# A change to a kernel

A Trainium2 kernel in raw Bass. Each change is traced through the code before it is run; then its result is given, and at the end why.

## The inputs

From the reference program:

~~~python
D_MODEL = 1024
BATCH = 1
SEQ = 2048
DEPTH = 1
DEC_BATCH = 1
DEC_SEQ = 32
PAST_LEN = 512
CHUNK = 64
WINDOW = 128
BAND_CHUNKS = WINDOW // CHUNK
CACHE_WIN = min(WINDOW, PAST_LEN)
HEAD_DIM = 64
N_Q_HEADS = 8
N_KV_HEADS = 2
GQA_GROUP = N_Q_HEADS // N_KV_HEADS
ATT_WIDTH = N_Q_HEADS * HEAD_DIM
KV_WIDTH = N_KV_HEADS * HEAD_DIM
ATT_SCALE = HEAD_DIM ** -0.5
RWKV_HEADS = 8
RWKV_HEAD = 64
RWKV_WIDTH = RWKV_HEADS * RWKV_HEAD
DECAY_LORA = 64
AAA_LORA = 64
GATE_LORA = 128
SHIFT_WIDTH = 3 * RWKV_WIDTH + DECAY_LORA + AAA_LORA + GATE_LORA
SHIFT_SPLITS = (RWKV_WIDTH, 2 * RWKV_WIDTH, 3 * RWKV_WIDTH,
                3 * RWKV_WIDTH + DECAY_LORA, 3 * RWKV_WIDTH + DECAY_LORA + AAA_LORA)
N_BRANCH = 2
GATE_WIDTH = N_BRANCH * D_MODEL
OFF_K = ATT_WIDTH
OFF_V = OFF_K + KV_WIDTH
OFF_RW = OFF_V + KV_WIDTH
OFF_GATE = OFF_RW + SHIFT_WIDTH
IN_WIDTH = OFF_GATE + GATE_WIDTH
D_FF = ((8 * D_MODEL + 3 * 256 - 1) // (3 * 256)) * 256
RMS_EPS = 1e-6
def setup_inputs(seed: int = 0) -> dict:
    key = jax.random.key(seed)
    ks = jax.random.split(key, 32)
    f32 = jnp.float32
    L = DEPTH
    nrm = lambda k, shape, scale: jax.random.normal(k, shape, f32) * scale
    return {
        'x_prompt': nrm(ks[0], (BATCH, SEQ, D_MODEL), 1.0),
        'x_sample': nrm(ks[1], (DEC_BATCH, DEC_SEQ, D_MODEL), 1.0),
        'cache_attn_k': nrm(ks[2], (L, DEC_BATCH, CACHE_WIN, N_KV_HEADS, HEAD_DIM), 1.0),
        'cache_attn_v': nrm(ks[3], (L, DEC_BATCH, CACHE_WIN, N_KV_HEADS, HEAD_DIM), 1.0),
        'state_rwkv': nrm(ks[4], (L, DEC_BATCH, RWKV_HEADS, RWKV_HEAD, RWKV_HEAD), 0.5),
        'state_shift': nrm(ks[5], (L, DEC_BATCH, 1, SHIFT_WIDTH), 1.0),
        'norm1_g': 1.0 + nrm(ks[6], (L, D_MODEL), 0.1),
        'w_in': nrm(ks[7], (L, D_MODEL, IN_WIDTH), D_MODEL ** -0.5),
        'attn_sinks': nrm(ks[8], (L, N_Q_HEADS), 1.0),
        'mu_shift': jax.random.uniform(ks[9], (L, SHIFT_WIDTH), f32),
        'w0': -1.0 + nrm(ks[10], (L, RWKV_WIDTH), 0.5),
        'w2': nrm(ks[11], (L, DECAY_LORA, RWKV_WIDTH), 0.5 * DECAY_LORA ** -0.5),
        'a0': nrm(ks[12], (L, RWKV_WIDTH), 0.1),
        'a2': nrm(ks[13], (L, AAA_LORA, RWKV_WIDTH), 0.5 * AAA_LORA ** -0.5),
        'g2': nrm(ks[14], (L, GATE_LORA, RWKV_WIDTH), GATE_LORA ** -0.5),
        'k_k': 1.0 + nrm(ks[15], (L, RWKV_WIDTH), 0.1),
        'k_a': 1.0 + nrm(ks[16], (L, RWKV_WIDTH), 0.1),
        'r_k': nrm(ks[17], (L, RWKV_HEADS, RWKV_HEAD), 0.1),
        'lnx_g': 1.0 + nrm(ks[18], (L, RWKV_WIDTH), 0.1),
        'lnx_b': nrm(ks[19], (L, RWKV_WIDTH), 0.02),
        'w_branch': nrm(ks[20], (L, N_BRANCH, ATT_WIDTH, D_MODEL), ATT_WIDTH ** -0.5),
        'w_out': nrm(ks[21], (L, D_MODEL, D_MODEL), D_MODEL ** -0.5),
        'norm2_g': 1.0 + nrm(ks[22], (L, D_MODEL), 0.1),
        'w_ffn_gate': nrm(ks[23], (L, D_MODEL, D_FF), D_MODEL ** -0.5),
        'w_ffn_up': nrm(ks[24], (L, D_MODEL, D_FF), D_MODEL ** -0.5),
        'w_ffn_down': nrm(ks[25], (L, D_FF, D_MODEL), D_FF ** -0.5),
        'final_norm_g': 1.0 + nrm(ks[26], (D_MODEL,), 0.1),
    }
def setup_inputs(seed=0):
    import zlib
    import numpy as np
    out = dict(_drawn_inputs(seed))
    spreads = {}
    factors = {'attn_sinks': 8.0, 'lnx_b': 8.0}
    for name, (base, spread) in spreads.items():
        noise = np.random.default_rng([zlib.crc32(name.encode()), seed]).standard_normal(out[name].shape)
        drawn = base * np.exp(spread * noise) if base else spread * noise
        out[name] = __import__('jax').numpy.asarray(drawn.astype(out[name].dtype))
    for name, factor in factors.items():
        out[name] = (out[name] * factor).astype(out[name].dtype)
    return out
~~~

## The kernel

This version passes the check below. Parts that the changes do not touch are left out, as marked.

~~~python
from contextlib import ExitStack
import concourse.bass as bass
from concourse import mybir
F32 = mybir.dt.float32
F32R = mybir.dt.float32r
ALU = mybir.AluOpType
ACT = mybir.ActivationFunctionType
AX = mybir.AxisListType.X
D = 1024
CH = 64
NSAMP = 32
KD = D // 128
# ... lines 13 to 18 left out
BT = 512
NB = 4
MT = BT + NSAMP
# ... lines 22 to 24 left out
PW = BT + CH
# ... lines 26 to 33 left out
SCALE = 64 ** -0.5
EXPM05 = 0.6065306597126334
LN2 = 0.6931471805599453
RMS_EPS = 1e-6
# ... lines 38 to 44 stand in the diff
def tokens(b):
    own = [(slice(0, BT), slice(CH + b * BT, CH + b * BT + BT))]
    return own + [(slice(BT, MT), slice(0, NSAMP))] if b == NB - 1 else own
def down_order(g, first):
# ... lines 49 to 70 left out
        self.quanta, self.tiles, self.units, self.start, self.by = [], [], [], {}, {}
# ... lines 72 to 118 left out
        self.by[stage, b, i] = t
# ... lines 120 to 157 left out
        for first in range(0, KD, per):
# ... lines 159 to 175 left out
def steps(engine, first, sample):
    chs = (0,) if sample else (0, 1)
    def each(*names):
        return [f"{n}{c}" for c in chs for n in names]
    def by(*names):
# ... lines 181 to 189 stand in the diff
            s += [f"{n}0"] + ([] if sample else [f"{n}E1", f"{n}O1"])
            if n in ("pt3", "dt"):
                s += ["svE0", "svO0"] if n == "pt3" else ["svE1", "svO1"] * (not sample)
        return s
# ... lines 194 to 205 stand in the diff
        return ["rwl"]
    if engine == "T2":
        return each("q0", "o1", "sa", "ds", "o2") + ["mean", "var"]
    s = ["s", "vt", "z", "a", "kn", "ptr", "pv", "x", "bo"]
    return s + by("lm", "s1_", "s2_", "s3_") + ["xv0"] + by("s4_", "tok", "s5_") + ["xv1"] * (not sample) + by("s6_", "s7_", "s8_", "lv") + ["g"]
# ... lines 211 to 213 left out
        self.sample, self.first = g == NB * NPAIR, g == 0
        self.chs = (0,) if self.sample else (0, 1)
# ... lines 216 to 221 left out
        self.before = before
        self.when = {}
    def at(self, engine, name):
        return self.base[engine] + (self.names[engine].index(name) + 1)
# ... lines 226 to 229 left out
    def t(self, visit, part=0.0):
        a, z = self.when[visit]
        return a + part * (z - a)
# ... lines 233 to 245 left out
        own = [p for p in pairs if p.b == b]
# ... lines 247 to 250 left out
        for p, after in zip(own, own[1:] + [None]):
# ... lines 252 to 256 left out
        at, open_ = start, {}
# ... lines 258 to 268 left out
def run(*streams):
# ... lines 270 to 274 left out
    while heads:
        head = min(heads, key=lambda x: x[0:2])
# ... lines 277 to 288 left out
def hybrid_layer(nc, x, w, col, mats, loras, kv_cache, st_in, shift_in,
# ... lines 290 to 296 left out
    with ExitStack() as ctx:
        def sem(name):
            return ctx.enter_context(nc.semaphore(name))
# ... lines 300 to 305 left out
        def place(name, shape, at, dt=F32):
            return nc.alloc_sbuf_tensor_at(name, shape, dt, offset=at)
        def new(name, shape, dt=F32):
            at = cursor[0]
            cursor[0] += size(shape)
            return place(name, shape, at, dt)
# ... lines 312 to 320 left out
        fh, fl = planes("fh", 4, at_r4), planes("fl", 4, at_r4 + 16 * MT)
# ... lines 322 to 329 left out
        ath = place("ath", [128, 4, PW], at_q, F32R)
        rwh, atl, rwl = rw_planes("rwh", 0), rw_planes("atl", 4), rw_planes("rwl", 8)
# ... lines 332 to 334 left out
        wh = [new(f"wh{i}", [128, WP], F32R) for i in range(4)]
        wl = [new(f"wl{i}", [128, WP], F32R) for i in range(4)]
        e1, acc, accn, rs = (new(n, [128, MT]) for n in ("e1", "acc", "accn", "rs"))
        cst = new("cst", [128, NCOL])
# ... lines 339 to 345 stand in the diff
        vmask = new("vmask", [128, CH])
        st = new("st", [128, 4, CH])
        pcol = new("pcol", [128, 8])
        sinks = new("sinks", [128, 2, 4])
        mxs = new("mxs", [128, 3, 8])
        at_s = cursor[0]
        kk, zz, aa, bon, cc, pp, ip, kt = (new(n, [128, 4, 128]) for n in "kk_ zz_ aa_ bon cc_ pp_ ip_ kt_".split())
# ... lines 353 to 358 left out
        at_y = cursor[0]
        yd, yo, xd, pt, zl = ([new(f"{n}{c}", [128, 4, CH]) for c in range(2)] for n in ("yd", "yo", "xd", "pt", "zl"))
        assert cursor[0] <= nc.sbuf_usable_end, cursor[0]
        xy = [place(f"xy{c}", [128, 2, 4, CH], at_s + (0, 5)[c] * 2048) for c in range(2)]
        xy4 = [place(f"xyb{c}", [128, 2, 4, CH], at_s + (4, 1)[c] * 2048) for c in range(2)]
        ptb = place("ptb", [128, 4, CH], at_s + 2 * 2048)
        pts = [[pt[0]] * 6, [ptb, pt[1]] * 3]
        sm = place("sm", [128, 2, 4, 128], at_lm - 4096)
# ... lines 367 to 372 stand in the diff
        at_b = at_m + 2 * KD * 4 * MT
        gb = [place(f"gb{i}", [128, 2, BT], at_b + i * 4096) for i in range(2)]
        gb3 = [place(f"gbl{i}", [128, 2, MT], at_b + i * 8 * MT) for i in range(2)]
        nsum, nrs, nt0 = (place(n, [128, MT], at_b + 8192 + i * 4 * MT) for i, n in enumerate(("nsum", "nrs", "nt0")))
# ... lines 377 to 379 left out
        PS = ctx.enter_context(nc.psum_tensor("PS", [128, 8, 512], F32))
        ini, ld, cst_ld = sem("ini"), sem("ld"), sem("cst_ld")
        w_ld = [sem(f"w_ld{i}") for i in range(2)]
        kept_ld, kept_st = ([sem(f"{n}{i}") for i in range(4)] for n in ("kept_ld", "kept_st"))
        hi_done, lo_done = sem("hi_done"), sem("lo_done")
        dense = sem("dense_quanta")
        evac = {"V": sem("dve_evac"), "A": sem("act_evac")}
        xs_a, fix, lmu, lor, gp1, lead_kv = (sem(n) for n in ("xs_act", "xs_first", "lead_mu", "lora_in", "gate_in", "lead_kv"))
        xin_ld = [sem(f"xin_ld{k}") for k in range(KD)]
        xres_ld = [sem(f"xres_ld{k}") for k in range(KD)]
        y_st = [sem(f"y_st{k}") for k in range(KD)]
        y_done = sem("y_done")
        g_st = [sem(f"g_st{k}") for k in range(KD)]
        g_ld = [sem(f"g_ld{i}") for i in range(2)]
        m_sum, m_hi, m_lo = sem("m_sum"), sem("m_hi"), sem("m_lo")
        f_e, f_acc, f_hi, f_lo = sem("f_e"), sem("f_acc"), sem("f_hi"), sem("f_lo")
        f_t = sem("f_tanh")
        h_t, h_hi, h_lo = sem("h_t"), sem("h_hi"), sem("h_lo")
        raw_hi, raw_lo, raw_p, f_s, f_v = sem("raw_hi"), sem("raw_lo"), sem("raw_p"), sem("f_scaled"), sem("f_prod")
        n1_sq, n1_add, n1_ms, n1_rs = sem("n1_sq"), sem("n1_add"), sem("n1_ms"), sem("n1_rs")
# ... lines 400 to 407 stand in the diff
            return plan.by[stage, b, i]
        def freed(t):
            e, n = plan.freed[t.n]
# ... lines 411 to 468 left out
                    return tile("W", b - 1, k).last + {"rawhi": 2.4, "sq": 3.4, "rawlo": 3.6, "add": 4.6}[part]
# ... lines 470 to 483 left out
                    return tile("W", b, k).last + {"sq": 2.4, "add": 3.7}[part]
# ... lines 485 to 493 left out
        def _(sp):
# ... lines 495 to 552 left out
                        t = tile("G", b, i)
# ... lines 554 to 572 left out
            def y_out():
# ... lines 574 to 579 left out
                first = CH + (NB - 1) * BT
# ... lines 581 to 586 left out
            def small():
                yield -100.0
                sp.dma_start(cst[:], col).then_inc(cst_ld, 16)
                for k in range(KD):
# ... lines 591 to 597 stand in the diff
                    sp.dma_start(sinks[half_rows(1 - par), 1, :], col[half_rows(par), cols]).then_inc(ld, 16)
                sp.dma_start(lora[:], loras).then_inc(ld, 16)
                sp.dma_start(kvp[:, :, KS:KS + CH], kv_cache[:, :, CH:2 * CH]).then_inc(ld, 16)
                sp.dma_start(shin[:], shift_in.rearrange("p a w -> p (a w)")).then_inc(ld, 16)
                sp.dma_start(kv_s[:, :, 0:128 - NSAMP], kv_cache[:, :, NSAMP:128]).then_inc(s_out, 16)
                t = tile("A", NB - 1, NRW + 5)
# ... lines 604 to 611 left out
                sp.wait_ge(V2, p.at("V2", "st21"))
# ... lines 613 to 615 left out
                sp.wait_ge(T2, p.at("T2", "o21"))
# ... lines 617 to 619 left out
                sp.wait_ge(V2, p.at("V2", "st20"))
# ... lines 621 to 626 left out
        def _(pe):
            def product():
                for n, (t, p, k) in enumerate(plan.quanta):
                    yield float(n)
                    piece, first = 2 * (n // KD) + p // 4, n == t.q[0]
# ... lines 632 to 638 left out
                    if first and t.n >= 3:
                        pe.wait_ge(*freed(plan.tiles[t.n - 3]))
                        for before in plan.tiles[t.n - 2:t.n]:
                            if before.spread != t.spread:
                                pe.wait_ge(*freed(before))
# ... lines 644 to 656 left out
                    elif t.stage == "Ba":
                        mv = (ath, atl)
                        if t.i == 0 and first:
                            pe.wait_ge(V2, last_pair(b).all("V2"))
                            pe.wait_ge(A2, last_pair(b).all("A2"))
# ... lines 662 to 669 left out
                    else:
                        mv = (fh[b], fl[b])
                        s = t.i // KD
                        if t.stage != "Fd1" and n < tile(t.stage, b, s * KD).q[0] + KD:
                            pe.wait_ge(f_lo, NFF * b + sum(GROUPS[:s]) + k + 1)
# ... lines 675 to 687 left out
            def norms1():
                for u, b in enumerate(USES):
                    yield n1_tag(b, 0, "ms")
                    if b == 0:
                        pe.wait_ge(ld, LDALL)
# ... lines 693 to 697 left out
            def norms2():
                for m, (what, b) in enumerate(SUMS):
# ... lines 700 to 703 left out
                        pe.wait_ge(n1_rs, 2 * len(USES))
                    if what[1:]:
                        pe.matmul(PS[:, 6 + int(what[1]), 0:HT], mat[:, M_ONE], accn[:, share(what, b)],
# ... lines 707 to 712 stand in the diff
                    mm = pe.matmul(PS[dst(c, par), bank_, col_ + CH * j:col_ + CH * j + CH],
                                   lhs(r, j, par), rhs(r, j, par), start=True, stop=True)
                return mm
            def of(t):
# ... lines 717 to 719 left out
            def own(c, par):
                return half_rows(par)
# ... lines 722 to 731 left out
            def front(pr):
                step = Order(pr, "T")
                W, n, b, prev = pr.w, pr.n, pr.b, pr.before
                def flat(t):
                    return t[:].rearrange("p a w -> p (a w)")[:, 0:4 * W]
# ... lines 737 to 739 left out
                if prev:
                    pe.wait_ge(V, prev.all("V"))
                    pe.wait_ge(A, prev.at("A", "gc"))
                pe.wait_ge(*freed(tile("A", b, NRW + 5)))
                if b == NB - 1:
                    pe.wait_ge(*freed(tile("G", b, 2 * KD - 1)))
# ... lines 746 to 752 left out
                mm.then_inc(Tn, 1)
# ... lines 754 to 756 left out
                mm.then_inc(Tn, 1)
# ... lines 758 to 762 left out
                pe.wait_ge(A, pr.at("A", "vt"))
# ... lines 764 to 766 left out
                    a = low_rank(3, slice(64, 128), 0, 12, j)
                step("z")
                z.then_inc(Tn, 1)
# ... lines 770 to 778 stand in the diff
                for c in pr.chs:
                    for j in range(4):
                        mm = pe.transpose(PS[:, 3 + c, 128 * j:128 * j + 128], sm[:, c, j, :], mat[:, M_ID])
                step("ptr")
                mm.then_inc(Tn, 1)
                yield pr.t("PV")
                pe.wait_ge(A, pr.at("A", f"ptr{pr.chs[-1]}"))
# ... lines 786 to 791 left out
                mm.then_inc(Tn, 1)
                pe.wait_ge(V, pr.at("V", "btO"))
                if prev:
                    pe.wait_ge(V2, prev.at("V2", "oc"))
                for j in range(4):
                    for c in pr.chs:
                        mm = tiles(c, own, home, 3 + 3 * c, 0, lambda r, j, par: ra[r, j * n + c, 1, :],
                                   lambda r, j, par: bkk[r, j * n + c, par ^ c, :], j)
# ... lines 800 to 808 stand in the diff
                                   lambda r, j, par: mat[r, M_ID, r], j)
                    step(f"xv{c}")
                    mm.then_inc(Tn, 1)
                yield pr.t("LM")
                pe.wait_ge(V, pr.at("V", "bv"))
                pe.wait_ge(A, pr.at("A", "ath"))
                if prev:
                    pe.wait_ge(V2, prev.at("V2", "oc"))
                    pe.wait_ge(A2, prev.at("A2", "v1"))
                for c in pr.chs:
# ... lines 819 to 825 left out
                    mm.then_inc(Tn, 1)
# ... lines 827 to 831 left out
                for j in range(4):
                    for c in pr.chs:
                        mm = tiles(c, home, own, 5 + 2 * c, 256, of(xd[c]), of(yd[c]), j)
                        if j == 3:
                            step(f"s1_{c}")
                            mm.then_inc(Tn, 1)
                yield pr.t("S2")
                for c in pr.chs:
                    pe.wait_ge(V, pr.at("V", f"lmE{c}"))
                    pe.wait_ge(A, pr.at("A", f"xy2{c}"))
                    if c == 0:
                        pe.wait_ge(G, pr.at("G", "pt10"))
# ... lines 844 to 849 left out
                for j in range(4):
                    for c in pr.chs:
                        mm = tiles(c, own, home, 5 + 2 * c, 0, part(xy[c], 0), of(pts[c][0]), j)
                        if j == 3:
                            step(f"s2_{c}")
                            mm.then_inc(Tn, 1)
                yield pr.t("S3")
                for c in pr.chs:
                    pe.wait_ge(V, pr.at("V", "pt2" + last(c)))
                    pe.wait_ge(A, pr.at("A", f"xy4{c}"))
# ... lines 860 to 933 left out
                for j in range(4):
                    for c in pr.chs:
                        mm = tiles(c, away, own, 5 + 2 * c, 0, lambda r, j, par: lm[c][r, par, j, CH:128],
                                   lambda r, j, par: sv[c][r, j, par, :], j)
                        if j == 3:
                            step(f"lv{c}")
                            mm.then_inc(Tn, 1)
# ... lines 941 to 944 left out
                mm.then_inc(Tn, 1)
                step.end()
            def tail(pr):
                step = Order(pr, "T2")
                W, n, prev = pr.w, pr.n, pr.before
                def flat(t):
                    return t[:].rearrange("p a w -> p (a w)")[:, 0:4 * W]
                b0_, b1_ = 6, 7
                for c in pr.chs:
                    yield pr.t(f"Q{c}")
                    if c:
                        pe.wait_ge(V2, pr.at("V2", "oO0"))
                    elif pr.sample:
                        pe.wait_ge(st_ld, 16)
                    elif prev:
                        pe.wait_ge(V2, prev.at("V2", "st21"))
# ... lines 961 to 963 left out
                    pe.wait_ge(A, pr.at("A", f"zl{pr.chs[-1]}"))
                    for j in range(4):
                        first = tiles(c, own, home, b1_, 0, lambda r, j, par: ra[r, j * n + c, 1, :], of(st), j)
                        mm = tiles(c, own, away, b0_, 0, of(st), lambda r, j, par: ra[r, j * n + c, 0, :], j)
                    step(f"q0{c}")
                    first.then_inc(T2, 1)
                    step(f"o1{c}")
                    mm.then_inc(T2, 1)
                    yield pr.t(f"SA{c}")
                    pe.wait_ge(V2, pr.at("V2", "xO1" if c else "x0"))
# ... lines 974 to 976 left out
                    mm.then_inc(T2, 1)
                    yield pr.t(f"DO{c}")
                    pe.wait_ge(V2, pr.at("V2", f"saO{c}"))
# ... lines 980 to 984 left out
                    mm.then_inc(T2, 1)
                    pe.wait_ge(A2, pr.at("A2", f"o1{c}"))
                    for j in range(4):
                        for par in range(2):
                            mm = pe.matmul(PS[half_rows(1 - par), b0_, CH * j:CH * j + CH], sv[c][:, j, par, :],
                                           lm[c][:, par, j, 0:CH], start=True, stop=True)
# ... lines 991 to 1003 stand in the diff
        def _(act):
            loaded = [None]
            def table(name):
# ... lines 1007 to 1013 left out
            def rounding():
                for h in (2 * u + i for u in plan.fresh for i in range(2)):
# ... lines 1016 to 1023 left out
                    act.activation(wh[h % 4][:], src, ACT.Copy).then_inc(hi_done, 1)
            def shifted():
                for b in range(NB):
                    for i in range(NRW):
                        t = tile("A", b, i)
# ... lines 1029 to 1037 left out
                        act.activation(view(rw[:, i, 0:T], b), product_, ACT.Copy, scale=omu[:, i:i + 1]).then_inc(xs_a, 1)
                        if b >= 2 and i == 0:
                            act.wait_ge(lmu, b - 1)
                        act.activation(lead[b % 2][:, i:i + 1], last, ACT.Copy).then_inc(xs_a, 1)
                        if b == NB - 1:
                            act.activation(shs[:, i:i + 1], PS[:, bank(t) + 1, HT - 1:HT], ACT.Copy).then_inc(xs_a, 1)
                    yield tile("A", b, NRW - 1).last + 4.2
                    act.wait_ge(*freed(tile("A", b, NRW - 1)))
# ... lines 1046 to 1053 left out
                        t = tile("G", b, i)
# ... lines 1055 to 1069 left out
            def ffn():
                for b in range(NB):
                    T = width(b)
                    for j in range(NFF):
# ... lines 1074 to 1092 left out
                        act.activation(fh[b][:, k, 0:T], acc[:, 0:T], ACT.Copy).then_inc(f_hi, 1)
                        if b == NB - 1 and j == NFF - 1:
                            log_table()
            def raw_first():
                for k in range(KD):
                    yield n1_tag(0, k, "rawhi")
                    act.wait_ge(xin_ld[k], loads(0))
                    act.activation(mh[0][:, k, :], xin[:, k, 0:BT], ACT.Copy, scale=cst[:, C_N1 + k:C_N1 + k + 1]).then_inc(raw_hi, 1)
            def norm1():
                for u, b in enumerate(USES):
                    bb = min(b, NB - 1)
                    T = width(bb)
                    for k in range(KD):
                        if b == NB:
                            yield n1_tag(b, k, "rawhi")
                            act.wait_ge(*freed(tile("W", bb, k)))
# ... lines 1109 to 1117 left out
                            act.wait_ge(*freed(tile("W", bb, k)))
# ... lines 1119 to 1121 left out
                                act.wait_ge(s, p.all(e))
                        if k >= 3:
                            act.wait_ge(n1_add, (KD - 1) * u + k - 2)
                        out = nsum if k == 0 else nt[k % 2]
# ... lines 1126 to 1131 stand in the diff
                    act.wait_ge(n1_rs, 2 * u + 1)
                    act.activation(nrs[:, 0:T], nrs[:, 0:T], ACT.Exp, scale=-0.5).then_inc(n1_rs, 1)
                    for k in range(KD) if b < NB else ():
                        yield n1_tag(b, k, "hi")
# ... lines 1136 to 1138 left out
                        act.activation(hh[bb][:, k, 0:T], nt[k % 2][:, 0:T], ACT.Copy).then_inc(h_hi, 1)
            def norm2(which):
                sq = [acc, e1]
                for m in which:
                    what, b = SUMS[m]
                    own = share(what, b)
                    for k in range(KD):
# ... lines 1146 to 1149 left out
                                act.wait_ge(*freed(tile("A", 0, NRAW - 1)))
                        else:
                            act.wait_ge(*freed(tile("W", b, k) if what == "N" else final(what, b, k)))
# ... lines 1153 to 1163 left out
                        act.activation(out[:, own], xres[b][:, k, own], ACT.Square).then_inc(n2_sq, 1)
# ... lines 1165 to 1177 left out
                    for k in range(KD) if what[0] != "F" else ():
# ... lines 1179 to 1181 left out
                        act.activation(hh[b][:, k, own], ring[k % 7][:, own], ACT.Copy).then_inc(h_hi, 1)
# ... lines 1183 to 1188 left out
            def front(pr):
                step = Order(pr, "A")
                W, n, b = pr.w, pr.n, pr.b
                def v4(t):
                    return t[:].rearrange("p a w -> p (a w)")[:, 0:4 * W]
                def go(name, out, in_, func, **kw):
                    step(name)
                    act.activation(out, in_, func, **kw).then_inc(A, 1)
                yield pr.t("S", 0.3)
                act.wait_ge(G, pr.at("G", "kk"))
                go("ksq", v4(pp), v4(kk), ACT.Square)
# ... lines 1200 to 1205 stand in the diff
                    for j in range(4):
                        tanh_table()
                        go(f"{name}{j}", v4(out)[:, W * j:W * j + W], PS[:, bank_, W * j:W * j + W], ACT.Tanh,
                           scale=0.5, bias=half0[:, j:j + 1])
                yield pr.t("KG", 0.12)
                act.wait_ge(V, pr.at("V", "msk" if pr.sample or pr.first else f"sub{pr.chs[-1]}"))
# ... lines 1212 to 1215 left out
                act.wait_ge(V, pr.at("V", "n1"))
                log_table()
                go("n2", v4(pp), v4(pp), ACT.Ln, scale=2.0 ** 20)
                act.wait_ge(A, pr.at("A", "n2"))
                go("n3", v4(pp), v4(pp), ACT.Exp, scale=-0.5, bias=bias[:, 2:3])
                yield pr.t("KG", 0.6)
                act.wait_ge(G, pr.at("G", "cm"))
                go("pm", v4(zz), v4(zz), ACT.Exp, scale=-0.5 * EXPM05)
                act.wait_ge(G, pr.at("G", "kkn"))
                go("p", v4(pp), v4(cc), ACT.Exp, scale=-0.5 * EXPM05)
                go("ip", v4(ip), v4(cc), ACT.Exp, scale=0.5 * EXPM05)
                yield pr.t("PTR", 0.3)
                act.wait_ge(Tn, pr.at("T", "ptr"))
# ... lines 1229 to 1234 stand in the diff
                   PS[:, 5, 0:256 * n].rearrange("p (c a w) -> p a c w", c=n, a=4), ACT.Copy)
                def flat2(t):
                    return t[:].rearrange("p k a w -> p (k a w)")
                def fl_(t):
                    return t[:].rearrange("p a w -> p (a w)")
                def copies(name, st_, out, bank_, width_):
                    for c in pr.chs:
                        act.wait_ge(Tn, pr.at("T", f"{st_}{c}"))
# ... lines 1243 to 1259 left out
                act.wait_ge(Tn, pr.at("T", "g"))
                go("gc", gg[:, 0:n], PS[:, 3, 0:4 * W].rearrange("p (a c w) -> p c a w", a=4, c=n), ACT.Copy, scale=0.5)
                step.end()
            def tail(pr):
                step = Order(pr, "A2")
                W = pr.w
                def fl(t):
                    return t[:].rearrange("p a w -> p (a w)")[:, 0:4 * W]
                def v4(t):
                    return fl(t).rearrange("p (a w) -> p a w", a=4)
                def go(name, out, in_, func, **kw):
                    step(name)
                    act.activation(out, in_, func, **kw).then_inc(A2, 1)
                for c in pr.chs:
                    yield pr.t(f"Q{c}", 0.5)
# ... lines 1275 to 1283 stand in the diff
                go("v1", fl(oo), PS[:, 7, 0:4 * W], ACT.Ln, bias=bias[:, 1:2], scale=1.0 / 64)
                act.wait_ge(A2, pr.at("A2", "v1"))
                go("v2", fl(oo), fl(oo), ACT.Exp, scale=-0.5)
                yield pr.t("VAR", 0.8)
                act.wait_ge(V2, pr.at("V2", "gate"))
# ... lines 1289 to 1295 left out
        def _(pool):
            def leads():
                for b in range(NB):
                    yield Q["A", b] + 2.2
                    if b:
# ... lines 1301 to 1304 left out
                        pool.wait_ge(T2, last_pair(b - 1).all("T2"))
# ... lines 1306 to 1314 left out
            def front(pr):
                step = Order(pr, "G")
                W, n, b = pr.w, pr.n, pr.b
                def own(name):
                    pool.wait_ge(G, pr.at("G", name))
                def v4(t):
                    return t[:].rearrange("p a w -> p (a w)")[:, 0:4 * W].rearrange("p (a w) -> p a w", a=4)
                def tt_(name, out, a, bb_, op):
                    step(name)
                    pool.tensor_tensor(out, a, bb_, op).then_inc(G, 1)
# ... lines 1325 to 1327 left out
                pool.wait_ge(Tn, pr.at("T", "s"))
# ... lines 1329 to 1332 left out
                pool.wait_ge(V, pr.at("V", "scan"))
# ... lines 1334 to 1370 left out
        def _(dve):
# ... lines 1372 to 1413 left out
            def projections():
                for b in range(NB):
                    for i in range(NRW):
                        t = tile("A", b, i)
# ... lines 1418 to 1437 left out
                    if b:
# ... lines 1439 to 1441 left out
                        first = rw[:, :, 0:1].rearrange("p a w -> p (a w)")
                        dve.tensor_tensor(first, first, leadmu[:], ALU.add).then_inc(fix, 1)
                        if b == NB - 1:
                            first = rw[:, :, BT:BT + 1].rearrange("p a w -> p (a w)")
# ... lines 1446 to 1451 left out
                        t = tile("A", b, NRW + i)
# ... lines 1453 to 1456 left out
                            dve.tensor_copy(view(q[:, i, 0:T], b), psv(t)).then_inc(evac["V"], 1)
# ... lines 1458 to 1461 left out
                            dve.tensor_copy(kvp[:, i - 4, CH:KS], psv(t)).then_inc(evac["V"], 1)
# ... lines 1463 to 1504 left out
                        t = tile("W", b, k)
# ... lines 1506 to 1531 left out
                            dve.sem_inc(evac["V"], 1)
# ... lines 1533 to 1550 left out
                dve.tensor_tensor(view(e1[:, 0:T], b), psv(t), r, ALU.mult).then_inc(evac["V"], 1)
# ... lines 1552 to 1561 left out
                dve.tensor_tensor(view(acc[:, 0:T], b), psv(u), r, ALU.mult).then_inc(evac["V"], 1)
# ... lines 1563 to 1603 left out
            def norm2(which):
                sq = [acc, e1]
                for m in which:
# ... lines 1607 to 1614 left out
                    for k in range(KD):
# ... lines 1616 to 1621 left out
                        first, gain = (KD * N1[b], C_N1) if what == "X" else (KD * N2[b], C_N2)
# ... lines 1623 to 1631 left out
            def front(pr):
                step = Order(pr, "V")
                W, n, b = pr.w, pr.n, pr.b
                def own(name):
                    dve.wait_ge(V, pr.at("V", name))
                def fl_(t):
                    return t[:].rearrange("p a w -> p (a w)")[:, 0:4 * W]
                def v4(t):
                    return fl_(t).rearrange("p (a w) -> p a w", a=4)
# ... lines 1641 to 1648 left out
                def tt_(name, out, a, bb_, op):
                    step(name)
                    dve.tensor_tensor(out, a, bb_, op).then_inc(V, 1)
# ... lines 1652 to 1665 left out
                dve.wait_ge(Tn, pr.at("T", "s"))
                for c in pr.chs:
                    lo, hi = (0, CH + NSAMP) if pr.sample else (CH, 128) if pr.first and c == 0 else (0, 128)
                    step(f"mx{c}")
                    dve.tensor_reduce(m0[:, 4 * c:4 * c + 4], q4(3 + c, 128)[:, :, lo:hi], AX, ALU.max).then_inc(V, 1)
# ... lines 1671 to 1673 left out
                for c in pr.chs:
                    stt_(f"sub{c}", sm[:, c], q4(3 + c, 128), SCALE,
                         m0[:, 4 * c:4 * c + 4].unsqueeze(2).to_broadcast([128, 4, 128]), ALU.mult, ALU.subtract)
                if pr.first or pr.sample:
                    own(f"sub{pr.chs[-1]}")
                    step("msk")
# ... lines 1680 to 1685 stand in the diff
                dve.wait_ge(A, pr.at("A", "z3"))
                ts_("zp", fl_(zz), fl_(zz), 1.0, ALU.add)
                vm = vmask[:].unsqueeze(1).to_broadcast([128, 4, CH])
                own("zp")
# ... lines 1690 to 1696 left out
                dve.wait_ge(A, pr.at("A", "es"))
# ... lines 1698 to 1701 left out
                own("den")
                step("rec")
                dve.reciprocal(m2_, m2_).then_inc(V, 1)
                own("rec")
# ... lines 1706 to 1713 stand in the diff
                stt_("kt2", v4(kt), v4(kt), 1.0, xs(4), ALU.add, ALU.mult)
                if pr.sample:
                    own("kt2")
                    tt_("ktm", v4(kt), v4(kt), vm, ALU.mult)
                yield pr.t("KG", 0.75)
                dve.wait_ge(G, pr.at("G", "kkn"))
# ... lines 1720 to 1724 left out
                dve.wait_ge(A, pr.at("A", "ip"))
                if pr.before:
                    dve.wait_ge(T2, pr.before.at("T2", f"o1{pr.before.chs[-1]}"))
# ... lines 1728 to 1732 left out
                if pr.before:
                    dve.wait_ge(V2, pr.before.at("V2", f"st2{pr.before.chs[-1]}"))
                step("pc")
                dve.tensor_copy(pcol[:, 0:4 * n], v8(pp)[:, :, CH - 1]).then_inc(V, 1)
# ... lines 1737 to 1743 left out
                for par in range(2):
                    yield pr.t("PTR", 0.4 + 0.4 * par)
                    r = half_rows(par)
                    dve.wait_ge(Tn, pr.at("T", "ptr"))
                    tt_("bt" + "EO"[par], slots(r, par), both(aa, r), both(ip, r), ALU.mult)
                for par in range(2):
                    yield pr.t("PV", 0.2 + 0.4 * par)
                    r = half_rows(par)
                    tt_("kt" + "EO"[par], slots(r, 1 - par), both(kt, r), both(ip, r), ALU.mult)
                yield pr.t("PV", 0.8)
                dve.wait_ge(A, pr.at("A", "ath"))
# ... lines 1755 to 1760 stand in the diff
                dve.wait_ge(Tn, pr.at("T", "x"))
                if pr.before:
                    dve.wait_ge(V2, pr.before.at("V2", "on"))
# ... lines 1764 to 1766 left out
                dve.wait_ge(Tn, pr.at("T", "bo"))
# ... lines 1768 to 1770 left out
                if pr.before:
                    dve.wait_ge(G2, pr.before.all("G2"))
                def masked(c, par):
                    tt_("lm" + "EO"[par] + str(c), lm[c][:, par], q4(4 + 2 * c + par, 128), mrep(M_LM, 4), ALU.mult)
                for c in pr.chs:
                    dve.wait_ge(Tn, pr.at("T", f"lm{c}"))
# ... lines 1777 to 1796 left out
                def grow(name, st_, bank_, k, src, dst):
                    for c in pr.chs:
                        dve.wait_ge(Tn, pr.at("T", f"{st_}{c}"))
# ... lines 1800 to 1827 left out
            def tail(pr):
                step = Order(pr, "V2")
                W, n = pr.w, pr.n
                def own(name):
                    dve.wait_ge(V2, pr.at("V2", name))
                def fl_(t):
                    return t[:].rearrange("p a w -> p (a w)")[:, 0:4 * W]
                def v4(t):
                    return fl_(t).rearrange("p (a w) -> p a w", a=4)
# ... lines 1837 to 1840 left out
                def tt_(name, out, a, bb_, op0):
                    step(name)
                    dve.tensor_tensor(out, a, bb_, op0).then_inc(V2, 1)
                b0_, b1_ = 6, 7
                def state(c):
                    dve.wait_ge(T2, pr.at("T2", f"ds{c}"))
# ... lines 1847 to 1850 left out
                def output(c):
                    dve.wait_ge(T2, pr.at("T2", f"o2{c}"))
# ... lines 1853 to 1856 left out
                for c in pr.chs:
                    yield pr.t(f"Q{c}", 0.25)
                    dve.wait_ge(T2, pr.at("T2", f"q0{c}"))
                    dve.wait_ge(A, pr.at("A", f"zl{c}"))
# ... lines 1861 to 1866 left out
                    dve.wait_ge(T2, pr.at("T2", f"sa{c}"))
                    for par, name in enumerate(("E", "O")):
                        r = home(c, par)
                        step(f"sa{name}{c}")
                        dve.tensor_copy(sv[c][r, :, par, :], q8(b1_, r)).then_inc(V2, 1)
# ... lines 1872 to 1882 stand in the diff
                own("on")
                tt_("lg", v4(op), v4(op), cv(cst, C_LG, 4, W), ALU.mult)
                own("lg")
                dve.wait_ge(G, pr.at("G", "lb"))
                tt_("ob", fl_(op), fl_(op), fl_(bon), ALU.add)
                own("ob")
                dve.wait_ge(A, pr.at("A", "gc"))
# ... lines 1890 to 1910 left out
def kernel(**inputs):
# ... lines 1912 to 1934 left out
    first = 0
# ... lines 1936 to 1953 left out
    mats = np.zeros((128, NMAT, 128), f32)
# ... lines 1955 to 1989 left out
~~~

## The check

Each version is built for the chip and then run in the instruction-level simulator with its race detector on. The run must end, and the outputs must be finite and agree with the reference within bounds. A version can fail by a data race, a semaphore race, a deadlock, NaN or inf, wrong values, a read of memory that it has not written, or a refusal by the build. The simulator fills memory that was never written with NaN and refuses most reads of bytes that still belong to an earlier tile. The race detector takes semaphore waits and drains, with what follows from them, as order. Queue order serves between TensorE's matmuls and transposes, except in the row-tile case below; on another engine it does not order a compute instruction's write after an earlier compute instruction's read, whatever the distance. It also counts as data races, when nothing orders them, two engines on one PSUM bank and 32-partition quadrant, reads included; two matmuls from different row tiles of one tiling mode into one bank and quadrant; and two Pool instructions in which different Q7 cores both read or both write the same 16 partitions, the cores being counted from each operand's start partition. A wait on an engine's compute instruction covers its earlier compute instructions. Most reads of SBUF or PSUM bytes last written under another tensor's name are refused, padding included.

## Change 1, to the kernel above

~~~diff
--- before.py
+++ after.py
@@ -38,7 +38,7 @@
 GN_EPS = 64e-5
 C_MU, C_W0, C_A0, C_KK, C_KA, C_RK, C_LG, C_LB = 0, 14, 18, 22, 26, 30, 34, 38
 C_N1, C_N2, C_NF, C_SINK, NCOL = 42, 50, 58, 66, 70
-M_ID, M_ONE, M_HEAD, M_LM, M_YD, M_XD, M_MEAN, NMAT = 0, 1, 2, 3, 4, 5, 6, 7
+M_ID, M_ONE, M_LM, M_YD, M_XD, M_HEAD, M_MEAN, NMAT = 0, 1, 2, 3, 4, 5, 6, 7
 NEG = -1e30
 def width(b):
     return MT if b == NB - 1 else BT
@@ -181,9 +181,9 @@
         return [f"{n}{c}" for n in names for c in chs]
     if engine == "V":
         s = by("mx") + ["mx2"] + by("sub") + ["msk"] * (first or sample) + ["sk"]
-        s += ["n1", "zp"] + ["lwm"] * sample + ["scan", "sum", "den", "rec", "pn", "kt1", "kt2"] + ["ktm"] * sample
+        s += ["ksl", "n1", "zp"] + ["lwm"] * sample + ["scan", "sum", "den", "rec", "pn", "kt1", "kt2"] + ["ktm"] * sample
         s += ["bb"] + ["bbm"] * sample
-        s += ["at", "rt", "pc", "btE", "btO", "ktE", "ktO", "atl", "xd0"] + ["xd1"] * (not sample) + ["bv"]
+        s += ["at", "rt", "pc", "btE", "btO", "ktE", "ktO", "atl", "bl", "xd0"] + ["xd1"] * (not sample) + ["bv"]
         s += each("lmO", "ydE", "ydO") + ["pt1E1", "pt1O1"] * (not sample) + each("lmE")
         s += ["yoE1", "yoO1"] * (not sample)
         for n in ("pt2", "pt3", "dt", "rr", "tt"):
@@ -194,12 +194,12 @@
     if engine == "V2":
         s = ["x0", "saE0", "saO0"] + (["st10", "st20", "oE0", "oO0", "xE1", "xO1", "saE1", "saO1"] if not sample else [])
         c = chs[-1]
-        return s + [f"oE{c}", f"oO{c}", f"st1{c}", f"st2{c}", "oc", "on", "lg", "ob", "gate"]
+        return s + [f"oE{c}", f"oO{c}", f"st1{c}", f"st2{c}", "ml", "oc", "sq", "vl", "on", "lg", "ob", "gate"]
     if engine == "A":
-        s = ["ksq", "vt", "z0", "z1", "z2", "z3", "a0", "a1", "a2", "a3", "ex", "es", "n2", "n3", "pm", "p", "ip"]
-        return s + by("ptr") + ["ath"] + by("xy2", "xy4", "x8", "tok", "d", "g", "h", "zl") + ["gc"]
+        s = ["ksq", "vt", "ksh", "z0", "z1", "z2", "z3", "a0", "a1", "a2", "a3", "ex", "es", "n2", "n3", "pm", "p", "ip"]
+        return s + by("ptr") + ["bh", "ath"] + by("xy2", "xy4", "x8", "tok", "d", "g", "h", "zl") + ["gc"]
     if engine == "A2":
-        return each("o1") + ["osq", "v1", "v2", "rwh"]
+        return each("o1") + ["mh", "vh", "v1", "v2", "rwh"]
     if engine == "G":
         return ["kk", "cm", "kkn", "bo1", "bo2", "pt10", "yoE0", "yoO0", "lb"]
     if engine == "G2":
@@ -339,7 +339,8 @@
         omu, leadmu, shmu, shin, shs = (new(n, [128, NRW]) for n in ("omu", "leadmu", "shmu", "shin", "shs"))
         lead = [new(f"lead{i}", [128, NRW]) for i in range(2)]
         hw0, ha0, hka = (new(n, [128, 4]) for n in ("hw0", "ha0", "hka"))
-        mat = new("mat", [128, M_MEAN, 128])
+        mat = new("mat", [128, M_HEAD, 128])
+        head = new("head", [128, 128], F32R)
         lora = new("lora", [128, 2, 512])
         bias = new("bias", [128, 4])
         scanm = new("scanm", [128, 8, CH])
@@ -367,6 +368,9 @@
         ptk = place("ptk", [128, 2, 4, 128], at_s)
         both_lm = place("both_lm", [128, 2, 2, 4, 128], at_lm)
         vtk, gg = both_lm[:, :, 0, 0:2, CH:128], both_lm[:, :, 1, :, CH:128]
+        cch, pph = (place(f"{n}h", [128, 4, 128], at_s + i * 2048, F32R) for n, i in (("cc", 4), ("pp", 5)))
+        ktl, ccl = (place(f"{n}l", [128, 4, 128], at_s + i * 2048, F32R) for n, i in (("kt", 7), ("cc", 4)))
+        oph, yol, ool = (place(n, [128, 4, 128], at_y + i * 2048, F32R) for n, i in (("oph", 0), ("yol", 1), ("ool", 2)))
         op, oo = place("op", [128, 4, 128], at_y), place("oo", [128, 4, 128], at_y + 4096)
         at_m = (at_s + 511) // 512 * 512
         mh, ml = planes("mh", KD, at_m), planes("ml", KD, at_m + KD * 4 * MT)
@@ -400,8 +404,9 @@
         n2_sq, n2_add, n2_ms, n2_rs = sem("n2_sq"), sem("n2_add"), sem("n2_ms"), sem("n2_rs")
         V, A, G, Tn = sem("dve_front"), sem("act_front"), sem("pool_front"), sem("pe_front")
         V2, A2, G2, T2 = sem("dve_tail"), sem("act_tail"), sem("pool_tail"), sem("pe_tail")
+        head_in = sem("head_in")
         stp_out, st_ld, s_out = sem("stp_out"), sem("st_ld"), sem("s_out")
-        LDALL = 16 * 7
+        LDALL = 16 * 8
         NINI = 11
         block = ctx.enter_context(nc.Block())
         def tile(stage, b, i):
@@ -591,7 +596,8 @@
                     yield -99.0 + 0.5 * k
                     sp.dma_start(xin[:, k, 0:BT], x[:, k, CH:CH + BT]).then_inc(xin_ld[k], 16)
                 yield -93.0
-                sp.dma_start(mat[:], mats[:, 0:M_MEAN]).then_inc(ld, 16)
+                sp.dma_start(mat[:], mats[:, 0:M_HEAD]).then_inc(ld, 16)
+                sp.dma_start(q[:, 0, 0:128], mats[:, M_HEAD]).then_inc(ld, 16)
                 cols = slice(C_SINK, C_SINK + 4)
                 sp.dma_start(sinks[:, 0, :], col[:, cols]).then_inc(ld, 16)
                 for par in range(2):
@@ -707,6 +713,9 @@
                                   start=True, stop=True).then_inc(n2_ms, 1)
                     else:
                         norm_sum(b, accn, 7).then_inc(n2_ms, 1)
+            def head_sum(bank_, n, hi, lo):
+                pe.matmul(PS[:, bank_, 0:n], head[:], hi[:].rearrange("p a w -> p (a w)")[:, 0:n], start=True, stop=False)
+                return pe.matmul(PS[:, bank_, 0:n], head[:], lo[:].rearrange("p a w -> p (a w)")[:, 0:n], start=False, stop=True)
             def tiles(c, src, dst, bank_, col_, lhs, rhs, j):
                 for par in range(2):
                     r = src(c, par)
@@ -770,9 +779,11 @@
                 step("a")
                 a.then_inc(Tn, 1)
                 yield pr.t("KG")
-                pe.wait_ge(V, pr.at("V", f"sub{pr.chs[-1]}"))
+                pe.wait_ge(V, pr.at("V", "ksl"))
+                if pr.first:
+                    pe.wait_ge(head_in, 1)
                 step("kn")
-                pe.matmul(PS[:, 4, 0:4 * W], mat[:, M_HEAD], flat(pp), start=True, stop=True).then_inc(Tn, 1)
+                head_sum(4, 4 * W, cch, ktl).then_inc(Tn, 1)
                 yield pr.t("PTR")
                 pe.wait_ge(V, pr.at("V", "pn"))
                 pe.wait_ge(A, pr.at("A", "a3"))
@@ -800,9 +811,9 @@
                 step("x")
                 mm.then_inc(Tn, 1)
                 yield pr.t("BO")
-                pe.wait_ge(G, pr.at("G", "bo2"))
+                pe.wait_ge(V, pr.at("V", "bl"))
                 step("bo")
-                pe.matmul(PS[:, 4, 0:4 * W], mat[:, M_HEAD], flat(cc), start=True, stop=True).then_inc(Tn, 1)
+                head_sum(4, 4 * W, pph, ccl).then_inc(Tn, 1)
                 def values(c):
                     for j in range(4):
                         mm = tiles(c, own, away, 3, 0, lambda r, j, par: xsl(8 + j, r, CH * c, CH * c + CH),
@@ -991,13 +1002,13 @@
                     step(f"o2{c}")
                     mm.then_inc(T2, 1)
                 yield pr.t("MEAN")
-                pe.wait_ge(V2, pr.at("V2", f"oO{pr.chs[-1]}"))
+                pe.wait_ge(V2, pr.at("V2", "ml"))
                 step("mean")
-                pe.matmul(PS[:, b0_, 0:4 * W], mat[:, M_HEAD], flat(oo), start=True, stop=True).then_inc(T2, 1)
+                head_sum(b0_, 4 * W, oph, yol).then_inc(T2, 1)
                 yield pr.t("VAR")
-                pe.wait_ge(A2, pr.at("A2", "osq"))
+                pe.wait_ge(V2, pr.at("V2", "vl"))
                 step("var")
-                pe.matmul(PS[:, b1_, 0:4 * W], mat[:, M_HEAD], flat(oo), start=True, stop=True).then_inc(T2, 1)
+                head_sum(b1_, 4 * W, yol, ool).then_inc(T2, 1)
                 step.end()
             run(product(), fronts(), tails(), norms1(), norms2())
         @block.scalar
@@ -1126,6 +1137,9 @@
                         act.activation(out[:, 0:T], src, ACT.Square).then_inc(n1_sq, 1)
                     yield n1_tag(b, 0, "ln")
                     act.wait_ge(n1_ms, u + 1)
+                    if b == 0:
+                        act.wait_ge(ld, LDALL)
+                        act.activation(head[:], q[:, 0, 0:128], ACT.Copy).then_inc(head_in, 1)
                     log_table()
                     act.activation(view(nrs[:, 0:T], bb), sums(bb, 6), ACT.Ln, bias=bias[:, 0:1], scale=1.0 / D).then_inc(n1_rs, 1)
                     yield n1_tag(b, 0, "ex")
@@ -1200,6 +1214,8 @@
                 yield pr.t("S", 0.5)
                 act.wait_ge(Tn, pr.at("T", "vt"))
                 go("vt", vtk[:, 0:n], PS[:, 5, 0:128 * n].rearrange("p (c k w) -> p c k w", c=n, k=2), ACT.Copy)
+                act.wait_ge(A, pr.at("A", "ksq"))
+                go("ksh", v4(cch), v4(pp), ACT.Copy)
                 yield pr.t("ZA", 0.3)
                 for name, bank_, out, half0 in (("z", 5, zz, hw0), ("a", 3, aa, ha0)):
                     act.wait_ge(Tn, pr.at("T", name))
@@ -1229,6 +1245,10 @@
                 act.wait_ge(V, pr.at("V", "at"))
                 for c in pr.chs:
                     go(f"ptr{c}", ptk[:, c].rearrange("p a w -> p (a w)"), PS[:, 3 + c, :], ACT.Copy)
+                yield pr.t("PTR", 0.8)
+                act.wait_ge(G, pr.at("G", "bo2"))
+                act.wait_ge(V, pr.at("V", "pc"))
+                go("bh", v4(pph), v4(cc), ACT.Copy)
                 yield pr.t("PV", 0.4)
                 act.wait_ge(Tn, pr.at("T", "pv"))
                 go("ath", ath[:, :, pr.c0:pr.c0 + W].rearrange("p a (c w) -> p a c w", c=n),
@@ -1275,9 +1295,12 @@
                     act.wait_ge(T2, pr.at("T2", f"o1{c}"))
                     go(f"o1{c}", v4(op)[:, :, CH * c:CH * c + CH],
                        PS[:, 6, 0:256].rearrange("p (a w) -> p a w", a=4), ACT.Copy)
+                yield pr.t(f"DO{pr.chs[-1]}", 0.6)
+                act.wait_ge(V2, pr.at("V2", f"oO{pr.chs[-1]}"))
+                go("mh", fl(oph), fl(oo), ACT.Copy)
                 yield pr.t("MEAN", 0.6)
                 act.wait_ge(V2, pr.at("V2", "oc"))
-                go("osq", fl(oo), fl(op), ACT.Square)
+                go("vh", fl(yol), fl(op), ACT.Square)
                 yield pr.t("VAR", 0.2)
                 act.wait_ge(T2, pr.at("T2", "var"))
                 log_table()
@@ -1680,6 +1703,11 @@
                     lo, hi = (CH + NSAMP, 128) if pr.sample else (0, CH)
                     dve.memset(sm[:, 0, :, lo:hi], NEG).then_inc(V, 1)
                 tt_("sk", c4(m1), sink, c4(m0), ALU.subtract)
+                yield pr.t("ZA", 0.2)
+                dve.wait_ge(A, pr.at("A", "ksh"))
+                if pr.before:
+                    dve.wait_ge(G, pr.before.at("G", "lb"))
+                tt_("ksl", fl_(ktl), fl_(pp), fl_(cch), ALU.subtract)
                 yield pr.t("KG", 0.1)
                 dve.wait_ge(Tn, pr.at("T", "kn"))
                 ts_("n1", fl_(pp), ps(4), 1e-24, ALU.max)
@@ -1706,8 +1734,6 @@
                 tt_("pn", heads(smn), heads(smn), m2_.unsqueeze(2).to_broadcast([128, 4 * n, 128]), ALU.mult)
                 yield pr.t("KG", 0.6)
                 dve.wait_ge(A, pr.at("A", "a3"))
-                if pr.before:
-                    dve.wait_ge(G, pr.before.at("G", "lb"))
                 stt_("kt1", v4(kt), v4(aa), -1.0, cv(hka, 0, 4, W), ALU.add, ALU.mult)
                 yield pr.t("KG", 0.68)
                 own("kt1")
@@ -1755,6 +1781,9 @@
                 tt_("atl", atl[:, :, pr.c0:pr.c0 + W].rearrange("p a (c w) -> p a c w", c=n),
                     PS[:, 5, 0:256 * n].rearrange("p (c a w) -> p a c w", c=n, a=4),
                     ath[:, :, pr.c0:pr.c0 + W].rearrange("p a (c w) -> p a c w", c=n), ALU.subtract)
+                yield pr.t("PV", 0.9)
+                dve.wait_ge(A, pr.at("A", "bh"))
+                tt_("bl", fl_(ccl), fl_(cc), fl_(pph), ALU.subtract)
                 def q8(bank_, r=slice(0, 128), c0=0, width_=CH):
                     return PS[r, bank_, c0:c0 + 4 * width_].rearrange("p (a w) -> p a w", a=4)
                 yield pr.t("BO", 0.2)
@@ -1872,11 +1901,18 @@
                     yield pr.t(f"DO{c}", 0.25)
                     for what in (output, state) if c == pr.chs[-1] else (state, output):
                         what(c)
+                dve.wait_ge(A2, pr.at("A2", "mh"))
+                tt_("ml", fl_(yol), fl_(oo), fl_(oph), ALU.subtract)
                 yield pr.t("MEAN", 0.25)
                 dve.wait_ge(T2, pr.at("T2", "mean"))
                 step("oc")
                 dve.scalar_tensor_tensor(out=fl_(op), in0=PS[:, b0_, 0:4 * W], scalar=-1.0 / 64, in1=fl_(oo),
                                          op0=ALU.mult, op1=ALU.add).then_inc(V2, 1)
+                own("oc")
+                tt_("sq", fl_(oo), fl_(op), fl_(op), ALU.mult)
+                dve.wait_ge(A2, pr.at("A2", "vh"))
+                own("sq")
+                tt_("vl", fl_(ool), fl_(oo), fl_(yol), ALU.subtract)
                 yield pr.t("VAR", 0.5)
                 dve.wait_ge(A2, pr.at("A2", "v2"))
                 tt_("on", fl_(op), fl_(op), fl_(oo), ALU.mult)
~~~

### Trace

1. Hunks in order:
- M_ indices permuted: LM 2, YD 3, XD 4, HEAD 5, MEAN 6.
- Name lists: V gains `ksl`, `bl`; V2 `ml`, `sq`, `vl`; A `ksh`, `bh`; A2 swaps `osq` for `mh`, `vh`.
- `mat` drops to 5 matrices, `head` F32R is added.
- F32R aliases: `cch`/`ccl` on slot 4 (cc), `pph` on slot 5 (pp), `ktl` on slot 7 (kt), `oph`/`yol`/`ool` at at_y+0/2048/4096.
- `head_in`; LDALL 112 to 128; head staged through `q[:, 0, 0:128]`.
- `head_sum` in kn and bo (bank 4), mean (bank 6), var (bank 7).
- ACT head copy, `ksh`, `bh`, `mh`, `vh`; DVE `ksl`, moved `lb` wait, `bl`, `ml`, `sq`, `vl`.

2. Constants. Does any `mat` slice fall outside five planes? ID, ONE, LM, YD and XD are 0 to 4, and `mats[:, 0:M_HEAD]` fills 0 to 4. LM, YD and XD stay consecutive. Bytes: 6*512 before, 5*512+512 now, so no growth. The host fill of `mats` is left out; the names it would use are unchanged in meaning.

3. `ld` count: mat, q staging, sinks slot 0, two in the `par` loop, lora, kvp, shin make 8, times 16 is 128. The `kv_s` load counts on `s_out`. LDALL fits, and every waiter demands the full total.

4. `head`. DMA writes `q`, ACT waits `ld >= 128` and reads it under name `q`, writing `head` as F32R. Can an evacuation overwrite `q` first? The q tiles are stage A, i from NRW on; after the raw tiles, PE needs `hh`, which ACT builds after `nrs`, behind this copy on its queue and through a semaphore chain. NRAW is left out, but scaled evacuation also needs `n1_rs`. PE waits `head_in >= 1` in the first pair; later pairs follow on the same queue. One increment meets one wait value. Copy needs no special table set, as the Trainium skill's ScalarE page says it is in every set.

5. `kn`. ACT: `ksq` writes pp, a wait on `ksq`, then `ksh` writes cch. Slot 4 earlier held xy4[0] and ccl of the previous pair. PE's front begins with `pe.wait_ge(V, prev.all("V"))`, ACT has waited this pair's T `vt`, and `G kk` covers previous Pool work. All old readers are closed off. DVE waits A `ksh`, then `ksl` writes ktl from pp and cch, both last written under those names. Slot 7's Pool reader is covered by the moved `lb` wait. PE waits `ksl`, which also covers `sub1` reading bank 4. `n1` overwrites pp only after T `kn`, and T `kn` follows `ksl` and so `ksh`. Scan over cc and `kt1` over kt come after `n1`'s wait. Ordered.

6. `bo`. ACT waits G `bo2` (cc final) and V `pc` (last printed pp reader, after `at`, `rt`), then writes pph. DVE waits A `bh`, and `bl` reads cc and pph and writes ccl over cc at identical addresses. Was cc last written as cc? Yes, by `bo2`. PE waits V `bl`. Bank 4 held `ptr1`'s source; ACT's `ptr1` precedes `bh`, hence is covered. Later xy[1] on slot 5 and xy4[0] on slot 4 are written only after T `s1_`/`s2_`, behind `bo` in PE order. The name lists put `bh` between ptr and ath, `bl` between atl and xd0, as the code does.

7. Does `bh` add a cycle? `pc` waits V2 of the previous `st21`, which needs A2 `o11` (Q1, 0.5) queued earlier on ACT. DVE already places `st21` (DO1, 0.25) before `pc`, and `bh` at PTR 0.8 is later than `pc`. `bo2`'s own waits are in omitted lines; PE needed it at BO before.

8. Tail, mean. With two chunks the last order is oE1, oO1, st11, st21, ml, matching the list. `mh` waits `oO1`, so all reads of op in `output` are over; it writes oph on op's bytes. `ml` waits A2 `mh` and writes yol = oo - oph. `mean` waits `ml`; the reads of banks 6 and 7 in `output` and `state` are earlier on DVE and covered. `oc` waits T2 `mean`, rewrites op under its own name.

9. Tail, variance. `own("oc")` orders `sq` writing oo after oc's read. `vh` waits `oc`, hence mean's read of yol, then writes yol from op. `vl` waits `vh` and `sq`, reads oo (last named oo) and yol, writes ool in place at the same addresses. `var` waits `vl`; `v1` writes oo after T2 `var`; `on` reads op and oo, both under their names. For the sample, 4W is 256 throughout and the views agree.

10. yol covers 2048 to 4095, which are yo0 and yo1 (1024 bytes each). Could the next front write yo while `var` reads yol? DVE waits the previous V2 `on` before xd0; `on` follows A2 `v2`, `v1`, T2 `var`. PE `lm` also waits A2 `v1`. Pool's yoE0 derives from data of those stages, though its wait lines are omitted. This pair's own yo readers on PE precede T2 `o2`, so `ml` comes later. Closed on the printed chain.

11. Queue order for waits: `ml` is issued in the DO1 0.25 resumption yet waits `mh`, issued at DO1 0.6; `vl` at MEAN 0.25 waits `vh` at MEAN 0.6. Could ACT hold, between these times, an instruction that waits a DVE instruction queued behind `ml`? Other pair instructions take their times from their own visits; dense evacuations wait on TensorE, whose buffer demand is three tiles back, so a sub-visit window is short against that. The visit placement (lines 247 to 268) is left out, so no printed pair closes a cycle, but the risk stays.

12. Legality and values: every new F32R moving operand is written as F32R by ACT or DVE; reading an F32R operand on DVE matches `atl`. N is at most 512, one bank. hi plus lo against the head matrix accumulates start then stop in one bank, with nothing between. Values keep near-fp32 accuracy.

13. Forecast: the riskiest new access is yol on the yo bytes, closed by DVE's wait for the previous `on`. The remaining doubt is a queue cycle through `ml` or `vl`, which no printed line completes. A pass is expected.

Verdict before the run: it passes the check (chance of passing: 77 in 100).

### Result

The version passed the check.

## Why change 1 passed

A near version failed with a data race:

~~~text
RaceCondition: Single-core race (core 0)
WRITE(mh_146) without proper synchronization with prior op WRITE(kt__110) that updates ld to 32, but this WRITE only waited on ld >= 0. The prior op is SDMA packets on HWDGE queue of SP (qSPDynamicHW) engines 0,1,2,3,4,5,6,7,8,9,10,11,12,13,14,15 (#14 on engine 0).
Prior Instruction I-176 :  SP DMACopy out=[dt.float32@kt__110_set:[[512, 128], [1, 128]]] in=[dt.float32@mats_set+640:[[896, 128], [1, 128]]] queue=qSPDynamicHW mode=Copy oob_is_err=True cce_op=AluOpType.bypass single_packet=False ant_dge_precooked=True  update:S[ld]+=16
[cut]
~~~

From that version to this one:

~~~diff
--- before.py
+++ after.py
@@ -598,5 +598,5 @@
                 yield -93.0
                 sp.dma_start(mat[:], mats[:, 0:M_HEAD]).then_inc(ld, 16)
-                sp.dma_start(kt[:, 0, :], mats[:, M_HEAD]).then_inc(ld, 16)
+                sp.dma_start(q[:, 0, 0:128], mats[:, M_HEAD]).then_inc(ld, 16)
                 cols = slice(C_SINK, C_SINK + 4)
                 sp.dma_start(sinks[:, 0, :], col[:, cols]).then_inc(ld, 16)
@@ -1138,4 +1138,7 @@
                     yield n1_tag(b, 0, "ln")
                     act.wait_ge(n1_ms, u + 1)
+                    if b == 0:
+                        act.wait_ge(ld, LDALL)
+                        act.activation(head[:], q[:, 0, 0:128], ACT.Copy).then_inc(head_in, 1)
                     log_table()
                     act.activation(view(nrs[:, 0:T], bb), sums(bb, 6), ACT.Ln, bias=bias[:, 0:1], scale=1.0 / D).then_inc(n1_rs, 1)
@@ -1207,7 +1210,4 @@
                     act.activation(out, in_, func, **kw).then_inc(A, 1)
                 yield pr.t("S", 0.3)
-                if pr.first:
-                    act.wait_ge(ld, LDALL)
-                    act.activation(head[:], kt[:, 0, :], ACT.Copy).then_inc(head_in, 1)
                 act.wait_ge(G, pr.at("G", "kk"))
                 go("ksq", v4(pp), v4(kk), ACT.Square)
~~~

The fragile place is where the head matrix waits before ACT turns it into F32R. The near version loaded it into `kt[:, 0, :]`, and `kt` starts at `at_s + 7 * 2048`, 14336 bytes in. `mh` starts at `at_s` rounded up to 512 and `mh[0]` spans 8 * 4 * 512 = 16384 bytes, so it covers those bytes. In `raw_first`, ACT writes `mh[0]` after waiting only on `xin_ld[k]`. That matches the message: WRITE(mh_146) against the DMA's WRITE(kt__110), which takes `ld` to 32, "only waited on ld >= 0".

The deciding rule comes from the message and the check: a write by an SP DMA and a write by an engine to shared bytes need a semaphore order, even under different names. The code supplies the overlap. The near copy also sat in the first pair's front, after these `mh` writes, so on a chip `head` would likely have held activations (not run).

This version loads into `q[:, 0, 0:128]`, whose placement is in left-out lines (that it lies clear of `mh` is inferred from the pass), and copies it in `norm1` at `b == 0` behind `act.wait_ge(ld, LDALL)`, before the `q` evacuations. The wait adds no cycle: PE itself waits `ld, LDALL` before the sum that `n1_ms` reports. `pe.wait_ge(head_in, 1)` orders the first use.

On a chip. No chip run of this version is shown, and a pass in the simulator leaves that open.

The trace in hindsight. The forecast was right. Step 4 decided it, with step 3's recount: eight loads of 16 give 128. Step 4 asked only whether an evacuation could overwrite `q`; it never compared the staging bytes with `mh`, which `raw_first` writes before any `ld` wait, and that is where the near version broke. Its evacuation argument rested on left-out lines, as did the Pool part of step 10 and the visit placement in step 11. Step 12's accuracy claim was a guess. The result settles, in the simulator, the queue cycle doubted in step 11, the values of step 12 and the reuse of the `yo` bytes in step 10.

To carry over. When a change stages a load in a buffer that is idle at that moment, compare its byte range with every alias, and check that each writer of shared bytes is ordered before the load or after the copy out, and each earlier reader of them before the load.
